# A change to a kernel

A Trainium2 kernel in Tile. Each change is traced through the code before it is run; then its result is given, and at the end why.

## The inputs

From the reference program:

~~~python
D_MODEL = 1024
BATCH = 1
SEQ = 1024
DEPTH = 1
GRID_W = 64
CTX_LEN = 256
ATT_HEADS = 16
ATT_KV_HEADS = 4
ATT_HEAD_DIM = 64
ATT_GROUP = ATT_HEADS // ATT_KV_HEADS
WINDOW = 128
ATT_BLOCK = 128
ROPE_BASE = 10000.0
ATT_SCALE = ATT_HEAD_DIM ** -0.5
ML_HEADS = 4
ML_QK_DIM = 128
ML_V_DIM = 256
ML_CHUNK = 128
D_FF = 2816
CONV_W = 3
EPS = 1e-6
NEG_INF = -1e30
ATT_Q_W = ATT_HEADS * ATT_HEAD_DIM
ATT_KV_W = ATT_KV_HEADS * ATT_HEAD_DIM
ML_QK_W = ML_HEADS * ML_QK_DIM
ML_V_W = ML_HEADS * ML_V_DIM
ML_GATE_W = 2 * 2 * ML_HEADS
IN_SPLITS = (ATT_Q_W, ATT_KV_W, ATT_KV_W, ML_QK_W, ML_QK_W, ML_V_W, ML_V_W, ML_GATE_W, D_MODEL, D_MODEL)
IN_W = ATT_Q_W + 2 * ATT_KV_W + 2 * ML_QK_W + 2 * ML_V_W + ML_GATE_W + 2 * D_MODEL
kernel_name = "hybrid_mlstm_swa_dit_layer"
_drawn_inputs = setup_inputs
def setup_inputs(seed: int = 0) -> dict:
    key = jax.random.key(seed)
    ks = jax.random.split(key, 24)
    f32 = jnp.float32
    def nrm(k, shape, scale):
        return jax.random.normal(k, shape, f32) * scale
    gate_offset = jnp.array([0.0, 3.0], f32).reshape(1, 1, 2, 1)
    return {
        "x": nrm(ks[0], (BATCH, SEQ, D_MODEL), 1.0),
        "c": nrm(ks[1], (BATCH, D_MODEL), 1.0),
        "ctx": nrm(ks[2], (BATCH, CTX_LEN, D_MODEL), 1.0),
        "c_ctx": nrm(ks[3], (D_MODEL,), 1.0),
        "w_mod": nrm(ks[4], (DEPTH, D_MODEL, 6 * D_MODEL), 0.5 * D_MODEL ** -0.5),
        "b_mod": nrm(ks[5], (DEPTH, 6 * D_MODEL), 0.02),
        "norm1_w": 1.0 + nrm(ks[6], (DEPTH, D_MODEL), 0.02),
        "w_in": nrm(ks[7], (DEPTH, D_MODEL, IN_W), D_MODEL ** -0.5),
        "q_norm_w": 1.0 + nrm(ks[8], (DEPTH, ATT_HEAD_DIM), 0.02),
        "k_norm_w": 1.0 + nrm(ks[9], (DEPTH, ATT_HEAD_DIM), 0.02),
        "attn_sink": nrm(ks[10], (DEPTH, ATT_HEADS), 0.5),
        "ml_gate_b": gate_offset + nrm(ks[11], (DEPTH, 2, 2, ML_HEADS), 0.3),
        "ml_norm_w": 1.0 + nrm(ks[12], (DEPTH, ML_V_W), 0.02),
        "w_branch_att": nrm(ks[13], (DEPTH, ATT_Q_W, D_MODEL), ATT_Q_W ** -0.5),
        "w_branch_ml": nrm(ks[14], (DEPTH, ML_V_W, D_MODEL), ML_V_W ** -0.5),
        "w_out": nrm(ks[15], (DEPTH, D_MODEL, D_MODEL), D_MODEL ** -0.5),
        "norm2_w": 1.0 + nrm(ks[16], (DEPTH, D_MODEL), 0.02),
        "w_up": nrm(ks[17], (DEPTH, D_MODEL, 2 * D_FF), D_MODEL ** -0.5),
        "conv_w": nrm(ks[18], (DEPTH, CONV_W, 2 * D_FF), CONV_W ** -0.5),
        "conv_b": nrm(ks[19], (DEPTH, 2 * D_FF), 0.02),
        "w_down": nrm(ks[20], (DEPTH, D_FF, D_MODEL), D_FF ** -0.5),
    }
def setup_inputs(seed=0):
    import zlib
    import numpy as np
    out = dict(_drawn_inputs(seed))
    spreads = {}
    factors = {'ctx': 4.151,
     'b_mod': 2.872,
     'norm1_w': 8.0,
     'q_norm_w': 8.0,
     'k_norm_w': 8.0,
     'attn_sink': 8.0,
     'ml_norm_w': 33.067,
     'norm2_w': 8.0,
     'conv_b': 8.0}
    for name, (base, spread) in spreads.items():
        noise = np.random.default_rng([zlib.crc32(name.encode()), seed]).standard_normal(out[name].shape)
        drawn = base * np.exp(spread * noise) if base else spread * noise
        out[name] = jnp.asarray(drawn.astype(out[name].dtype))
    for name, factor in factors.items():
        out[name] = (out[name] * factor).astype(out[name].dtype)
    return out
~~~

## The kernel

This version passes the check below. Parts that the changes do not touch are left out, as marked.

~~~python
import math
from contextlib import ExitStack, nullcontext
import concourse.bass as bass
import concourse.tile as tile
from concourse import mybir
from concourse._compat import with_exitstack
F32 = mybir.dt.float32
F32R = mybir.dt.float32r
AF = mybir.ActivationFunctionType
ALU = mybir.AluOpType
AX = mybir.AxisListType
PSUM = bass.MemoryType.PSUM
DRAM = bass.MemoryType.DRAM
P = 128
D = 1024
L = 1024
NCTX = 256
NT = NCTX + L
KT = D // P
NB = L // P
NCB = NCTX // P
NBLK = NT // P
HD = 64
# ... lines 24 to 33 left out
class Ctx:
    pass
def copy_act(nc, out, in_, scale=1.0):
    return nc.scalar.activation(out, in_, AF.Copy, scale=scale)
def split_from(nc, hi, lo, src, both=False):
# ... lines 39 to 41 left out
class Weights:
    def __init__(self, nc, tc, ctx, width, bufs, raw_bufs, name):
        self.nc = nc
        self.W = width
        self.name = name
        self.n = 0
        self.rp = ctx.enter_context(tc.tile_pool(name=f"{name}_raw", bufs=raw_bufs, reuse_waits="tile"))
        self.hp = ctx.enter_context(tc.tile_pool(name=f"{name}_h", bufs=bufs, reuse_waits="tile"))
        self.lp = ctx.enter_context(tc.tile_pool(name=f"{name}_l", bufs=bufs, reuse_waits="tile"))
    def pair(self, src, n, block=None):
# ... lines 52 to 59 left out
        h, lo = self.halves(i, n)
        self.last = split_from(nc, h, lo, raw)
        return h, lo
    def halves(self, i, n):
        h = self.hp.tile([P, 2, self.W], F32R, tag="h", name=f"{self.name}h{i}")[:, :, :n]
        lo = self.lp.tile([P, 2, self.W], F32R, tag="l", name=f"{self.name}l{i}")[:, :, :n]
        return h, lo
    def load(self, src, n, block=None):
        out = []
        for k2 in range(KT // 2):
            h, lo = self.pair(src[:, 2 * k2 : 2 * k2 + 2, :], n, block)
            for j in range(2):
                out.append((h[:, j], lo[:, j]))
        return out
def mm3(nc, ps, lhs, rhs, ls, rs, start=True, stop=True):
# ... lines 75 to 81 left out
def sl(a, n):
    return slice(a, a + n)
@with_exitstack
def layer_kernel(ctx: ExitStack, tc: tile.TileContext, A: dict, out: bass.AP, dbg=None):
    nc = tc.nc
    dbg = dbg or {}
    cp = ctx.enter_context(tc.tile_pool(name="cp", bufs=1, reuse_waits="tile"))
    dr = ctx.enter_context(tc.tile_pool(name="dr", bufs=1, space=DRAM, reuse_waits="tile"))
    ident = cp.tile([P, P], F32, name="ident")
    nc.sync.dma_start(ident, A["ident"])
# ... lines 92 to 98 left out
    V_C, V_N1, V_N2, V_BM, V_CB, V_CW = 0, 16, 24, 32, 80, 124
    mods = cp.tile([P, 4, KT], F32, name="mods")
    m2 = cp.tile([P, 3, KT], F32, name="m2")
    g_d = [dr.tile([1, D], F32, name=f"g{i}_d") for i in range(2)]
# ... lines 103 to 111 stand in the diff
    hL = [hp.tile([P, L], F32R, name=f"hL{k}") for k in range(KT)]
    hT = list(zip(hH, hL))
    gtile = hp.tile([P, NBLK, 16], F32, name="gtile")
    gb = hp.tile([P, 16], F32, name="gb")
    def mm_tile(name):
        return ps1.tile([P, 512], F32, tag="mm", name=name)
# ... lines 118 to 133 stand in the diff
        at = attention_setup(E, st)
        stage_startup(E, at)
        if "hT" in dbg:
            for k in range(KT):
# ... lines 138 to 143 stand in the diff
    if "sga" in dbg:
        dump(nc, tc, sga_d, dbg["sga"])
        dump(nc, tc, sgm_d, dbg["sgm"])
    if dbg.get("stop") in ("hT", "att"):
        ph1.close()
        psx.close()
        return
    with ExitStack() as st:
        stage_mlstm(E, st)
    if "mlT" in dbg:
        dump(nc, tc, mlT_d, dbg["mlT"])
    ph1.close()
    if dbg.get("stop") == "ml":
        psx.close()
        return
    with ExitStack() as st:
        stage_tail(E, st)
    psx.close()
def dump(nc, tc, src, dst):
    with tc.tile_pool(name="dump", bufs=2, reuse_waits="tile") as dp:
# ... lines 164 to 168 left out
    E.wmod = pool.tile([P, 512], F32, tag="wmod", name=f"wmb{n}", bufs=1)
    E.nc.sync.dma_start(E.wmod, E.A["w_modB"][n // KT][:, n % KT])
def mod_product(E, pool, n, last):
# ... lines 172 to 174 left out
        E.macc = pool.tile([P, 512], F32, tag="macc", name=f"macc{i}", bufs=1)
        E.maccs[i] = E.macc
# ... lines 177 to 183 left out
    if n + 1 < last:
        mod_load(E, pool, n + 1)
def mod_row(E, pool, i, bank=None, row=None):
    nc, q, o, acc = E.nc, i // 2, i % 2 * 4, E.maccs[i]
    ps = E.tp_tile(f"ms{i}") if bank is None else bank
    for j in range(4):
        nc.tensor.matmul(ps[:, j : j + 1], acc[:, j * P : (j + 1) * P], E.expo[:, 0:1], start=True, stop=True)
    b0 = 32 + (2 + q) * KT + o
    nc.vector.scalar_tensor_tensor(
        E.m2[:, q % 3, o : o + 4], ps[:, :4], -2.0, E.vecT[:, b0 : b0 + 4], op0=ALU.mult, op1=ALU.add
    )
    if i in (1, 7):
        pg = E.tp_tile(f"gT{q}") if bank is None else bank[:, P:]
        nc.tensor.transpose(pg[:KT, :P], E.m2[:, 0], E.ident)
        row = (pool.tile([P, 512], F32, tag="wmod", name=f"grow{q}", bufs=1) if row is None else row)[:KT, :P]
        nc.vector.tensor_copy(row, pg[:KT, :P])
        nc.sync.dma_start(E.g_d[q // 3].rearrange("o (k c) -> (o k) c", c=P), row)
def attention_setup(E, st):
# ... lines 202 to 209 stand in the diff
    TA = [ap.tile([P, NB, HD], F32, name=f"TA{i}") for i in range(2)]
    TB = [ap.tile([P, NB, HD], F32, name=f"TB{i}") for i in range(2)]
    def constants():
        nc.sync.dma_start(qw[:, 0], A["q_norm_w"].to_broadcast([P, HD]))
        nc.sync.dma_start(qw[:, 1], A["k_norm_w"].to_broadcast([P, HD]))
    def tables(cs):
# ... lines 216 to 223 stand in the diff
            w1 = qw[:, i, None, 0:32].to_broadcast([P, NB, 32])
            w2 = qw[:, i, None, 32:64].to_broadcast([P, NB, 32])
            nc.gpsimd.tensor_tensor(TA[i][:, :, 0:32], cosb, w1, op=ALU.mult)
            nc.gpsimd.tensor_tensor(TA[i][:, :, 32:64], cosb, w2, op=ALU.mult)
            nc.vector.scalar_tensor_tensor(TB[i][:, :, 0:32], sinb, -1.0, w2, op0=ALU.mult, op1=ALU.mult)
            nc.gpsimd.tensor_tensor(TB[i][:, :, 32:64], sinb, w1, op=ALU.mult)
# ... lines 230 to 236 stand in the diff
    mm_tile, tp_tile, s_tile, wts = E.mm_tile, E.tp_tile, E.s_tile, E.wts
    H = KT // 2
    with ExitStack() as st:
        sp = st.enter_context(tc.tile_pool(name="st1", bufs=1, reuse_waits="tile"))
        wp = st.enter_context(tc.tile_pool(name="stw", bufs=2, reuse_waits="tile"))
        xp = st.enter_context(tc.tile_pool(name="stx", bufs=11, reuse_waits="tile"))
        def block(name):
            return xp.tile([P, D], F32, tag="x", name=name)
        rows = sp.tile([P, 2, P], F32, name="vrows")
        nc.sync.dma_start(rows, A["vecs"].rearrange("(a p) c -> p a c", p=P))
        pv = tp_tile("pv")
        for a in range(2):
            nc.tensor.transpose(pv[:, a * P : (a + 1) * P], rows[:, a], ident)
# ... lines 250 to 254 left out
        ss = sp.tile([P, NBLK], F32, name="ss")
        rs = sp.tile([P, NBLK], F32, name="rs")
        def load(i):
            t = block(f"x{i}")
            src = A["ctx"][i * P : (i + 1) * P] if i < NCB else A["x"][(i - NCB) * P : (i - NCB + 1) * P]
            nc.sync.dma_start(t, src)
            return t
        def norm(i, t, late=None):
            junk = wp.tile([P, D], F32, tag="junk", name=f"xj{i}", bufs=1)
            with ExitStack() as pin:
                if late is not None:
                    pin.enter_context(tc.issue_after(late.ins))
                nc.scalar.activation(junk, t, AF.Square, accum_out=ss[:, i : i + 1])
            nc.gpsimd.tensor_scalar(ss[:, i : i + 1], ss[:, i : i + 1], 1.0 / D, EPS, op0=ALU.mult, op1=ALU.add)
            nc.gpsimd.tensor_tensor(rs[:, i : i + 1], ss[:, i : i + 1], expo[:, 0:1], op=ALU.pow)
            nc.vector.tensor_scalar(t, t, rs[:, i : i + 1], None, op0=ALU.mult)
        pm0 = s_tile("pm0")
        pm = [[pm0[0:2, 0:512], pm0[32:34, 512:1024]], [mm_tile("pm2")[0:2], mm_tile("pm3")[32:34]]]
        bT = vecT[:, 32:48].rearrange("p (s k) -> p s k", s=2)
        def modulation(i):
            mrow = sp.tile([P, 1024], F32, name=f"mrow{i}", tag="mrow")[:2]
            nc.vector.tensor_copy(mrow[:, 0:512], pm[i][0])
            copy_act(nc, mrow[:, 512:1024], pm[i][1])
            pT = tp_tile(f"pmT{i}")
            for j in range(8):
                nc.tensor.transpose(pT[:, 2 * j : 2 * j + 2], mrow[:, j * P : (j + 1) * P], ident[:2, :2])
# ... lines 281 to 293 left out
        def turn_context(k2):
            pt = tp_tile(f"xct{k2}")
# ... lines 296 to 340 left out
        def both(ps, w, n, ks):
# ... lines 342 to 345 left out
        def latent(t, k):
            pt = tp_tile(f"xt{t}_{k}")
            for c in range(4):
                nc.tensor.transpose(pt[:, c * P : (c + 1) * P], X[4 * t + c][:, k * P : (k + 1) * P], ident)
            hi, lo = E.hT[k]
# ... lines 351 to 373 left out
        def context_keys():
            for c in range(NCB):
# ... lines 376 to 384 left out
                with tc.issue_after(behind.ins):
                    nc.vector.tensor_tensor(
                        kv4, ps[:, :256].rearrange("p (h d) -> p h d", d=HD), rstd[:, :, None].to_broadcast([P, NKV, HD]), op=ALU.mult
                    )
                nc.vector.tensor_tensor(kv4, kv4, at.qw[:, 1, None, :].to_broadcast([P, NKV, HD]), op=ALU.mult)
                kk, kl = k_stack(kf, NKV, f"c{c}")
                for src, dst in ((kk, at.KcA), (kl, at.KcB)):
                    pt = tp_tile(f"kct{c}")
                    for h in range(NKV):
                        nc.tensor.transpose(pt[:, h * P : (h + 1) * P], src[:, h * P : (h + 1) * P], ident)
                    copy_act(nc, dst[:, :, c * P : (c + 1) * P], pt.rearrange("p (h t) -> p h t", h=NKV))
        cs = sp.tile([P, NB, HD], F32, name="cs")
        for i in range(4):
            if i % 2:
                ps2 = s_tile(f"cx{i}")
                pcx = [ps2[:, c * 512 : (c + 1) * 512] for c in range(NCB)]
            else:
                pcx = [mm_tile(f"cx{i}_{c}") for c in range(NCB)]
            w = []
            for k in range(0, KT, 2):
                h, lo = wts.pair(A["w_cx"][i][:, k : k + 2, :], 388, block)
                w += [(h[:, j], lo[:, j]) for j in range(2)]
                both(pcx, w + [None] * (KT - len(w)), 388, (k,))
# ... lines 408 to 411 left out
            if i == 2:
                at.tables(cs)
            if i == 0:
                context_keys()
            for c in range(NCB):
# ... lines 417 to 420 left out
                if mk > 0:
                    copy_act(nc, kvx[:, :mk], ps[:, :mk], scale=DQK ** -0.5)
                    nc.sync.dma_start(E.kx_d[c][:, a : a + mk], kvx[:, :mk])
                if mk < mv:
                    nc.vector.tensor_copy(kvx[:, mk:mv], ps[:, mk:mv])
                    nc.sync.dma_start(E.vx_d[c][:, a + mk - 512 : a + mv - 512], kvx[:, mk:mv])
                if mv < 388:
                    nc.vector.tensor_tensor(E.gtile[:, c], ps[:, mv:388], E.gb, op=ALU.add)
# ... lines 429 to 435 stand in the diff
    pp = st.enter_context(tc.tile_pool(name="atp", bufs=4, reuse_waits="tile"))
    fp = st.enter_context(tc.tile_pool(name="atf", bufs=2, reuse_waits="tile"))
    dp = st.enter_context(tc.tile_pool(name="atm", bufs=1, reuse_waits="tile"))
    G = {}
    S1, S2, S3, S4 = {}, {}, {}, {}
    def proj(g, b):
        if b == 0:
            G[g] = dict(
                w=wts.load(A["w_att0"] if g == 0 else A["w_att"][g - 1], 400 if g == 0 else 384),
                KA=kp.tile([P, L], F32R, tag="KA", name=f"KA{g}"),
                KB=kp.tile([P, L], F32R, tag="KB", name=f"KB{g}"),
                V=kp.tile([P, NB, P], F32R, tag="V", name=f"V{g}"),
            )
        n = f"{g}_{b}"
        ps = mm_tile(f"pq{n}")
        wn = 400 if g == 0 else 384
        mm3(nc, ps[:, :wn], hT, G[g]["w"], sl(b * P, P), sl(0, wn))
        if g == 0:
            nc.vector.tensor_tensor(E.gtile[:, NCB + b], ps[:, 384:400], E.gb, op=ALU.add)
        V = G[g]["V"]
        copy_act(nc, V[:, b, 0:HD], ps[:, 320:384])
        nc.vector.tensor_tensor(V[:, b, HD:P], ps[:, 320:384], V[:, b, 0:HD].bitcast(F32), op=ALU.subtract)
        sq = wp.tile([P, 320], F32, tag="sq", name=f"sq{n}", bufs=1)
        nc.scalar.activation(sq, ps[:, :320], AF.Square)
        ss = wp.tile([P, 8], F32, tag="ss", name=f"ss{n}", bufs=6)
        nc.vector.tensor_reduce(ss[:, :5], sq.rearrange("p (h d) -> p h d", d=HD), axis=AX.X, op=ALU.add)
        nc.gpsimd.tensor_scalar(ss[:, :5], ss[:, :5], 1.0 / HD, EPS, op0=ALU.mult, op1=ALU.add)
        nc.gpsimd.tensor_tensor(ss[:, :5], ss[:, :5], expo[:, :5], op=ALU.pow)
        nc.gpsimd.tensor_scalar(ss[:, :4], ss[:, :4], -(HD ** -0.5), 1.0, op0=ALU.mult, op1=ALU.mult)
        qf = wp.tile([P, 320], F32, tag="qf", name=f"qf{n}", bufs=2)
        t2 = wp.tile([P, 320], F32, tag="t2", name=f"t2{n}", bufs=2)
        for i, (o, nh) in enumerate(((0, 4), (256, 1))):
            w = nh * HD
            src = ps[:, o : o + w].rearrange("p (h d) -> p h d", d=HD)
            q3 = qf[:, o : o + w].rearrange("p (h d) -> p h d", d=HD)
            t3 = t2[:, o : o + w].rearrange("p (h d) -> p h d", d=HD)
            def tb(T, a, z):
                return T[:, b, None, a:z].to_broadcast([P, nh, z - a])
            nc.vector.tensor_tensor(q3, src, tb(TA[i], 0, 64), op=ALU.mult)
            nc.vector.tensor_tensor(t3[:, :, 0:32], src[:, :, 32:64], tb(TB[i], 0, 32), op=ALU.mult)
            nc.vector.tensor_tensor(t3[:, :, 32:64], src[:, :, 0:32], tb(TB[i], 32, 64), op=ALU.mult)
        nc.gpsimd.tensor_tensor(qf, qf, t2, op=ALU.add)
        S1[(g, b)] = (qf, ss)
    def stacks(g, b):
        n = f"{g}_{b}"
        qf, ss = S1.pop((g, b))
        kf = wp.tile([P, 2, HD], F32, tag="kf", name=f"kf{n}", bufs=2)
        nc.vector.tensor_scalar(kf, qf[:, None, 256:320].to_broadcast([P, 2, HD]), ss[:, 4:5], None, op0=ALU.mult)
        pt = tp_tile(f"qt{n}")
        for i in range(2):
# ... lines 486 to 502 stand in the diff
        n = f"{g}_{b}"
        QT, ss = S2.pop((g, b))
# ... lines 505 to 540 stand in the diff
        Ps, b0, b1 = S3.pop((g, b))
        nk = b1 - b0 + NCB
        po = mm_tile(f"po{n}")
        parts = []
        def values(kb, prior=None):
            ph, plo = parts[kb]
            v = G[g]["V"][:, b0 + kb] if kb < b1 - b0 else Vc[:, kb - (b1 - b0), g]
            with behind(prior):
                nc.tensor.matmul(po, v, ph, start=kb == 0, stop=False)
                nc.tensor.matmul(po, v, plo, start=False, stop=kb == nk - 1)
# ... lines 551 to 557 stand in the diff
            parts.append((ph, plo))
            if kb >= 2:
                values(kb - 2)
        values(nk - 2)
        values(nk - 1, FILL.products(6))
        o2 = wp.tile([HD, 512], F32, tag="o2", name=f"o2{n}", bufs=1)
        copy_act(nc, o2, po[HD:P])
        nc.vector.tensor_tensor(o2, po[0:HD], o2, op=ALU.add)
        nc.sync.dma_start(
            attT_d[g * 256 : (g + 1) * 256, b * P : (b + 1) * P].rearrange("(h d) t -> d h t", d=HD),
# ... lines 568 to 570 left out
    def behind(prior):
        return nullcontext() if prior is None else tc.issue_after(prior.ins)
    class Filler:
        def __init__(self):
            self.todo = []
        def products(self, n, prior=None):
            last = None
            while self.todo and n:
                with behind(prior):
                    last = self.todo.pop(0)()
                n -= 1
            return last
    FILL = Filler()
    FILL.tile = None
    def filler(n):
# ... lines 586 to 595 left out
        ps = E.fl_tile(f"g{c}_{t}")
        ts = sl(t * 512, 512)
# ... lines 598 to 600 left out
        FILL.todo = [one(i, w, x) for i, (w, x) in enumerate(todo)]
        FILL.tile = c, t, ps
    def filled():
        if not FILL.todo and FILL.tile is None:
            return
        FILL.products(len(FILL.todo))
        c, t, ps = FILL.tile
        FILL.tile = None
        o = fp.tile([P, 512], F32, tag="fo", name=f"fo{c}_{t}", bufs=1)
        copy_act(nc, o, ps)
# ... lines 611 to 613 left out
    seq = [(g, b) for g in range(NKV) for b in range(NB)]
# ... lines 615 to 631 left out
        filled()
        if done < 48:
            mod_product(E, dp, done, 48)
            done += 1
# ... lines 636 to 644 stand in the diff
    mlw = mp.tile([P, 2 * MLH], F32, name="mlw")
    nc.sync.dma_start(mlw, A["ml_norm_w"])
    mlmask = mp.tile([P, 2, P], F32, name="mlmask")
    nc.sync.dma_start(mlmask, A["mlmask"])
# ... lines 649 to 669 left out
    def load_kv(h):
        src, w = A["w_ml"][h], []
        for k2 in range(KT // 2):
            if h == 0 or k2 < KT // 2 - 1:
                hi, lo = wts.pair(src[:, 2 * k2 : 2 * k2 + 2, :], 384)
            else:
                hi, lo = wts.halves(f"kv{h}", 384)
                for j in range(2):
                    raw = bp.tile([P, 512], F32, tag="b512", name=f"wr{h}_{j}")[:, :384]
                    nc.sync.dma_start(raw, src[:, 2 * k2 + j, :])
                    E.wkv = split_from(nc, hi[:, j], lo[:, j], raw, both=True)
            w += [(hi[:, j], lo[:, j]) for j in range(2)]
# ... lines 682 to 703 left out
    def proj_q(h):
# ... lines 705 to 707 left out
        for t in range(2):
            ps = mm_tile(f"q{h}_{t}")
            mm3(nc, ps, w, hT, sl(0, DQK), sl(t * 512, 512))
            qh, ql = b512(f"qh{h}_{t}"), b512(f"ql{h}_{t}")
# ... lines 712 to 714 left out
    def trans_k(h):
        kT = []
        for t in range(2):
            pt = tp_tile(f"kT{h}_{t}")
# ... lines 719 to 734 left out
    def gate_math():
        with ExitStack() as s2:
            gp = s2.enter_context(tc.tile_pool(name="gt", bufs=1, reuse_waits="tile"))
# ... lines 738 to 772 left out
            def to_rows(src, name):
                pt = tp_tile(f"gT{name}")
# ... lines 775 to 811 left out
            pd = tp_tile("gdec")
# ... lines 813 to 825 left out
            for i, (nm, src) in enumerate((("g", g), ("wI", wI), ("wK", wK), ("em", em))):
                nc.tensor.transpose(pcs[:, i * P : (i + 1) * P], nat(src, f"gn{nm}"), ident)
# ... lines 828 to 830 left out
            GC.update(u_d=u_d, dec=dec, col=lambda nm, r: call[:, cols[nm] + r : cols[nm] + r + 1])
# ... lines 832 to 851 left out
    def decays(h, pin):
        with pin:
            for i in range(2):
                for d, _ in orders(h):
# ... lines 856 to 858 left out
                    for c in range(4):
                        nc.scalar.activation(u[:, c], u[:, c], AF.Exp, bias=GC["col"]("g", r0 + c))
    EARLY = 2
    def states(h):
        col, ks, VA = GC["col"], H[h]["k"], H[h]["V"]
        Cs = [None, None]
        CHL = [{}, {}]
        def update(d, i, c):
            r = rowidx(d, h, c)
            nm = f"{h}_{d}_{i}"
            kh = wp.tile([P, DQK], F32R, tag="kwh", name=f"kwh{nm}", bufs=3)
            kl = wp.tile([P, DQK], F32R, tag="kwl", name=f"kwl{nm}", bufs=3)
# ... lines 871 to 877 stand in the diff
                nc.vector.tensor_copy(Cs[d], pd[:, :DVA])
            else:
                nc.vector.scalar_tensor_tensor(
                    Cs[d], Cs[d], GC["dec"][:, r : r + 1], pd[:, :DVA], op0=ALU.mult, op1=ALU.add
                )
            if i >= NCB - 1:
                ch = wp.tile([P, DVA], F32R, tag=f"CH{d}", name=f"CH{nm}", bufs=3)
                cl = wp.tile([P, DVA], F32R, tag=f"CL{d}", name=f"CL{nm}", bufs=3)
                split_from(nc, ch, cl, Cs[d])
                CHL[d][i + 1] = (ch, cl)
        for i in range(EARLY):
            for d, order in orders(h):
                update(d, i, order[i])
        H[h].update(update=update, CHL=CHL)
    def core(h):
# ... lines 893 to 895 left out
        VA, CHL, update = hd["V"], hd["CHL"], hd["update"]
        SD = [[None, None], [None, None]]
        pS = []
        for t in range(2):
            pS.append(mm_tile(f"S{h}_{t}"))
            for c in range(4):
                mm3(nc, pS[t][:, c * P : (c + 1) * P], [kT[t]], [qT[t]], sl(c * P, P), sl(c * P, P))
        for t, d in [(i ^ d, d) for i in range(2) for d, _ in orders(h)]:
            Dm = DM.pop((h, t, d))
            nc.vector.tensor_tensor(Dm, pS[t].rearrange("p (c t) -> p c t", c=4)[:, :: (1, -1)[d]], Dm, op=ALU.mult)
            sh, slo = b512(f"sh{h}_{t}_{d}"), b512(f"sl{h}_{t}_{d}")
            split_from(nc, sh, slo, Dm.rearrange("p c t -> p (c t)"))
            SD[d][t] = (sh, slo)
        hf = rp.tile([P, NB, DV], F32, tag="hf", name=f"hf{h}", bufs=1)
        def output(d, i, c, first):
# ... lines 911 to 914 left out
            ps = tp_tile(f"o{nm}")
            mm3(nc, ps[:, :DVA], [SD[d][t]], [VA[c]], sl(o if d == 0 else 3 * P - o, P), sl(0, DVA))
            pi = (E.fl_tile if (i + d) % 2 else tp_tile)(f"i{nm}")
            mm3(nc, pi[:, :DVA], [qT[t]], [CHL[d].pop(i)], sl(o, P), sl(0, DVA))
            num = wp.tile([P, 260], F32, tag="num", name=f"nm{nm}", bufs=3)
            nc.scalar.activation(num[:, :257], pi[:, :257], AF.Copy, scale=col("wI", r))
# ... lines 921 to 941 left out
    def halves(h):
# ... lines 943 to 957 left out
    def turn(h):
        hf = H[h]["hf"]
        for t in halves(h):
            for v in range(2):
                pt = tp_tile(f"mt{h}_{t}_{v}")
# ... lines 963 to 967 left out
    E.sums_d = {n: dr.tile([P, 4, KT // 2, 512], F32, name=f"{n}_d") for n in ("s_ba", "t_at", "s_bm")}
# ... lines 969 to 971 left out
        two = [rp.tile([P, 4, DV], F32, tag="sg", name=f"{n}{i}_{j}", bufs=2) for j in range(2)]
# ... lines 973 to 994 left out
    bp = st.enter_context(tc.tile_pool(name="mlb", bufs=15, reuse_waits="tile"))
    wp = st.enter_context(tc.tile_pool(name="mlw", bufs=2, reuse_waits="tile"))
    rp = st.enter_context(tc.tile_pool(name="mlr", bufs=2, reuse_waits="tile"))
# ... lines 998 to 1021 left out
def stage_tail(E, st):
    nc, tc, A, ident, expo, vecT, dr, out, dbg = E.nc, E.tc, E.A, E.ident, E.expo, E.vecT, E.dr, E.out, E.dbg
    attT_d, mlT_d, sga_d, sgm_d = E.attT_d, E.mlT_d, E.sga_d, E.sgm_d
    mm_tile, tp_tile, s_tile = E.mm_tile, E.tp_tile, E.s_tile
    V_N2, V_BM, V_CB, V_CW = 24, 32, 80, 124
    tp1 = st.enter_context(tc.tile_pool(name="tl1", bufs=1, reuse_waits="tile"))
    sX, sA = ExitStack(), ExitStack()
    left = lambda name, bufs: sX.enter_context(tc.tile_pool(name=name, bufs=bufs, reuse_waits="tile"))
# ... lines 1030 to 1037 left out
    def load_raw(src, nm, ks=range(2)):
# ... lines 1039 to 1044 left out
    def load_w(src, nm, gate=None, ks=range(2), raws=None):
        out = []
        for k4 in ks:
            raw = (raws or load_raw(src, nm, [k4]))[k4]
            for k2 in range(2):
# ... lines 1050 to 1052 left out
                h, lo = op4(f"{nm}h{k4}_{k2}"), op4(f"{nm}l{k4}_{k2}")
# ... lines 1054 to 1060 left out
    mp = sM.enter_context(tc.tile_pool(name="tlm", bufs=1, reuse_waits="tile"))
    gp = sM.enter_context(tc.tile_pool(name="tlg", bufs=1, reuse_waits="tile"))
# ... lines 1063 to 1070 left out
    tiles = [(n, t, c) for n in range(2) for t in range(2) for c in range(4)]
# ... lines 1072 to 1086 left out
    def factors(src, wb, T, S):
        rows = lambda k, t: lambda k0: src[(k + k0) * P : (k + k0 + 2) * P, t].rearrange("(k p) t -> p k t", p=P)
        cols8 = lambda n, k: lambda k0: wb[n][:, k + k0 : k + k0 + 2]
        sums = lambda s, i: lambda k0: s[:, i, k0 : k0 + 2]
# ... lines 1091 to 1145 left out
        got, before = {}, y1
# ... lines 1147 to 1225 left out
    accp = sA.enter_context(tc.tile_pool(name="accp", bufs=8, side="right", reuse_waits="tile"))
# ... lines 1227 to 1232 left out
        ps = mm_tile(f"op{n}_{b}")
# ... lines 1234 to 1252 left out
    def scale(b, dst=None):
# ... lines 1254 to 1261 left out
    def affine(f, pt, k):
        nc.scalar.activation(f, pt, AF.Identity, bias=m2[:, 0, k : k + 1], scale=m2[:, 1, k : k + 1])
    def raw0(k):
        return acc[k // 2][:, (k % 2) * 512 : (k % 2 + 1) * 512]
    def first_half(k0):
        for k in range(k0, k0 + H):
            pt = tp_tile(f"x2t{k}")
            for c in range(4):
                nc.tensor.transpose(pt[:, c * P : (c + 1) * P], xs[c][k // 4][:, (k % 4) * P : (k % 4 + 1) * P], ident)
            affine(raw0(k), pt, k)
            put("b11" if k < H else "b21", k % H, raw0(k))
    RAW, t2r = [[], []], g1b.rearrange("p (k t) -> p k t", k=H)
    cols = slice(0, 256), slice(256, 512)
    sub = lambda o, a, b: nc.vector.tensor_tensor(o, a, b, op=ALU.subtract)
    def pair_sums(g, k, f):
        pt = tp_tile(f"x2p{g}_{k}")
        for i in range(2):
            for c in range(2):
                o = (2 * i + c) * P
                nc.tensor.transpose(pt[:, o : o + P], acc[4 + 2 * g + c][:, (k + i * H) * P : (k + i * H + 1) * P], ident)
        for i in range(2):
            affine(f[:, cols[i]], pt[:, cols[i]], k + i * H)
        RAW[g].append(f)
# ... lines 1285 to 1298 left out
    E.w_early = 3
    def weight_sums(k, a0, a1, b0, b1, eng=None):
        for w, i, o in ((a0, 0, k), (a1, 1, k), (b0, 0, NK + k), (b1, 1, NK + k)):
            (eng or nc.sync).dma_start(w, A["w_dn"][i, :, o])
        sub(a0, a1, a0)
        sub(a1, b1, a1)
        sub(b1, b1, a0)
# ... lines 1306 to 1312 stand in the diff
        lambda tag, n: accp.tile([P, L], F32, tag="a", name=n), B,
    )
    with tc.issue_after(SPLIT["m", 12].ins):
        w = load_w(A["w_o"][0], "wo0")
    raw = load_raw(A["w_o"][1], "wo1")
    for i, b in enumerate((4, 5, 6, 7, 0, 1, 2, 3)):
# ... lines 1319 to 1321 left out
        sq = square(b, 0)
        if 2 <= i < 2 + E.w_early:
            with tc.issue_after(sq.ins):
                weight_sums(i - 2, *[x512(f"w{x}{i - 2}", F32, 5 + i % 2) for x in range(4)], eng=nc.scalar)
# ... lines 1326 to 1334 stand in the diff
    xs = [(x512(f"xna{b}", F32, 4), x512(f"xnb{b}", F32, 4)) for b in range(4)]
    for b in range(4):
        for n in range(2):
            nc.vector.tensor_scalar(xs[b][n], acc[b][:, n * 512 : (n + 1) * 512], RS[b][:, 3:4], None, op0=ALU.mult)
# ... lines 1339 to 1343 left out
    scale(4)
    U.lead(0)
    U.prep_apart(0, lambda n, dt=F32R: x512(n, dt, 1))
    scale(5)
# ... lines 1348 to 1353 left out
    scale(6)
# ... lines 1355 to 1361 left out
    scale(7)
# ... lines 1363 to 1380 left out
    E.__dict__.update(xm_d=xm_d, g2b=g2b, T=T, weight_sums=weight_sums, sA=sA, sX=sX, x512=x512, rawp=rawp, op4=op4, op2=op2, accp=accp, U=U)
    stage_ffn(E, st)
def product(nc, ps, lhs, rhs, start, stop=True):
# ... lines 1384 to 1386 left out
        nc.tensor.matmul(ps, lh, rh, start=start and i == 0, stop=False, skip_group_check=True)
        nc.tensor.matmul(ps, lh, rl, start=False, stop=False, skip_group_check=True)
        nc.tensor.matmul(ps, ll, rh, start=False, stop=stop and i == n - 1, skip_group_check=True)
class Units:
    def __init__(self, nc, src, raw, op4, op2, bank, out, B):
        self.nc, self.src, self.raw, self.op4, self.op2, self.bank, self.out, self.B = nc, src, raw, op4, op2, bank, out, B
# ... lines 1393 to 1453 left out
    def prep2_apart(self, j):
        h, lo = [self.v(self.op4(f"q2{x}{j}")) for x in "hl"]
# ... lines 1456 to 1481 left out
def stage_ffn(E, st):
    nc, tc, A, vecT, dr, out = E.nc, E.tc, E.A, E.vecT, E.dr, E.out
# ... lines 1484 to 1517 left out
    def rows(src, k0, cs):
# ... lines 1519 to 1580 left out
    dx = st.enter_context(tc.tile_pool(name="ffx", bufs=4, side="right", reuse_waits="tile"))
# ... lines 1582 to 1624 left out
    banks = {}
    ix = 0
    for p in range(7):
        ps = banks[p] = banks[p - 2] if p in (2, 5, 6) else (yb if p % 2 else xb)(p)
# ... lines 1629 to 1676 left out
def host_arrays(inp):
# ... lines 1678 to 1683 left out
    a["ctx"] = f["ctx"][0]
    a["ident"] = np.eye(P, dtype=np.float32)
    a["vecs"] = np.concatenate(
# ... lines 1687 to 1692 left out
    a["w_modA"] = np.stack([pk(np.concatenate([wm[:, i * 512 : i * 512 + 512], wm[:, 1024 + i * 512 : 1536 + i * 512]], axis=1)) for i in range(2)])
    a["w_modB"] = np.stack([pk(wm[:, 2048 + q * 512 : 2560 + q * 512]) for q in range(8)])
# ... lines 1695 to 1699 left out
    cat = lambda *w: pk(np.concatenate(w, axis=1))
    qkv = [(aq[:, g * 256 : (g + 1) * 256], ak[:, g * 64 : (g + 1) * 64], av[:, g * 64 : (g + 1) * 64]) for g in range(4)]
    a["w_att0"] = cat(*qkv[0], mg)
    a["w_att"] = np.stack([cat(*qkv[g]) for g in range(1, 4)])
    cx = np.concatenate([mk, mv, mg], axis=1)
    a["w_cx"] = np.stack([pk(cx[:, i * 388 : (i + 1) * 388]) for i in range(4)])
    kv = [(mk[:, h * 128 : (h + 1) * 128], mv[:, h * 256 : (h + 1) * 256]) for h in range(4)]
    a["w_ml"] = np.stack([cat(*kv[h]) for h in range(4)])
    a["w_mlqo"] = np.stack([cat(mq[:, h * 128 : (h + 1) * 128], mo[:, h * 256 : (h + 1) * 256]) for h in range(4)])
    a["w_g"] = np.stack([pk(w[:, c * P : (c + 1) * P]) for w in (ga, gm) for c in range(8)])
    def halves(w):
        return np.stack([pk(w[:, :512]), pk(w[:, 512:])])
    a["w_ba"], a["w_bm"], a["w_o"] = halves(f["w_branch_att"][0]), halves(f["w_branch_ml"][0]), halves(f["w_out"][0])
    wu = f["w_up"][0]
    a["w_up"] = np.stack(
        [cat(wu[:, u * P : (u + 1) * P], wu[:, DFF + u * P : DFF + (u + 1) * P]) for u in range(NFC)]
    )
    a["w_dn"] = halves(f["w_down"][0])
    a["q_norm_w"], a["k_norm_w"], a["sink"] = f["q_norm_w"], f["k_norm_w"], f["attn_sink"]
    a["gate_b"] = f["ml_gate_b"].reshape(1, 16)
    a["ml_norm_w"] = f["ml_norm_w"].reshape(8, P).T
    t = np.arange(L)
    inv = (np.float32(10000.0) ** (-np.arange(16, dtype=np.float32) / np.float32(16))).astype(np.float32)
    row, colp = (t // 64).astype(np.float32), (t % 64).astype(np.float32)
    ang = np.concatenate([row[:, None] * inv, colp[:, None] * inv], axis=1).astype(np.float32)
    a["rope"] = np.concatenate([np.cos(ang), np.sin(ang)], axis=1).astype(np.float32)
    i = np.arange(P)
# ... lines 1727 to 1734 stand in the diff
    return {k: np.ascontiguousarray(v) for k, v in a.items()}
def kernel(**inputs):
    import numpy as np
    import concourse.bacc as bacc
# ... lines 1739 to 1741 left out
    A = {
# ... lines 1743 to 1750 left out
~~~

## The check

Each version is built for the chip and then run in the instruction-level simulator with its race detector on. The run must end, and the outputs must be finite and agree with the reference within bounds. A version can fail by a data race, a semaphore race, a deadlock, NaN or inf, wrong values, a read of memory that it has not written, or a refusal by the build. The simulator fills memory that was never written with NaN and refuses most reads of bytes that still belong to an earlier tile. Tile gives a tile its slot at its first write; tiles of one tag take their slots in the order in which the code first writes them, while other ready work may be reordered; a deadlock over slots is found when the kernel is built.

## Change 1, to the kernel above

~~~diff
--- before.py
+++ after.py
@@ -103,9 +103,18 @@
     sil = cp.tile([P, KT, 2], F32, name="sil")
     psx = ExitStack()
     ps1 = psx.enter_context(tc.tile_pool(name="ps_mm", bufs=2, space=PSUM, reuse_waits="tile"))
-    pst = psx.enter_context(tc.tile_pool(name="ps_tp", bufs=3, space=PSUM, reuse_waits="tile"))
+    pst = psx.enter_context(tc.tile_pool(name="ps_tp", bufs=2, space=PSUM, reuse_waits="tile"))
     psx_s = ExitStack()
-    pss = psx_s.enter_context(tc.tile_pool(name="ps_s", bufs=1, space=PSUM, reuse_waits="tile"))
+    psx.callback(psx_s.close)
+    PS = Ctx()
+    def banks(tag, n, bufs, third):
+        psx_s.close()
+        pool = psx_s.enter_context(tc.tile_pool(name=f"ps_{tag}", bufs=bufs, space=PSUM, reuse_waits="tile"))
+        setattr(PS, tag, lambda name: pool.tile([P, n], F32, tag=tag, name=name))
+        PS.third, PS.turn = None, 0
+        if third:
+            PS.third = psx_s.enter_context(tc.tile_pool(name=f"ps_{tag}t", bufs=1, space=PSUM, reuse_waits="tile"))
+    banks("s", 1024, 1, True)
     ph1 = ExitStack()
     hp = ph1.enter_context(tc.tile_pool(name="hTp", bufs=1, reuse_waits="tile"))
     hH = [hp.tile([P, L], F32R, name=f"hH{k}") for k in range(KT)]
@@ -118,16 +127,19 @@
     def fl_tile(name):
         return ps1.tile([P, 512], F32, tag="fl", name=name, bufs=1)
     def tp_tile(name):
+        PS.turn += 1
+        if PS.third is not None and PS.turn % 3 == 0:
+            return PS.third.tile([P, 512], F32, tag="tq", name=name)
         return pst.tile([P, 512], F32, tag="tp", name=name)
     def s_tile(name):
-        return pss.tile([P, 1024], F32, tag="s", name=name)
+        return PS.s(name)
     kx_d = dr.tile([NCB, P, MLH * DQK], F32, name="kx_d")
     vx_d = dr.tile([NCB, P, MLH * DV], F32, name="vx_d")
     E = Ctx()
     E.__dict__.update(
         nc=nc, tc=tc, A=A, ident=ident, expo=expo, vecT=vecT, mods=mods, m2=m2, g_d=g_d, maccs={}, hT=hT, gtile=gtile, gb=gb, dr=dr, out=out,
         attT_d=attT_d, mlT_d=mlT_d, sga_d=sga_d, sgm_d=sgm_d, kx_d=kx_d, vx_d=vx_d, sil3=sil, sil=sil[:, :, 0], dbg=dbg,
-        mm_tile=mm_tile, fl_tile=fl_tile, tp_tile=tp_tile, s_tile=s_tile, psx_s=psx_s,
+        mm_tile=mm_tile, fl_tile=fl_tile, tp_tile=tp_tile, s_tile=s_tile, banks=banks, PS=PS,
     )
     E.wts = Weights(nc, tc, ph1, 400, 5, 2, "w1")
     with ExitStack() as st:
@@ -138,6 +150,7 @@
                 nc.sync.dma_start(dbg["hT"][0, k * P : (k + 1) * P], hH[k].bitcast(F32))
                 nc.sync.dma_start(dbg["hT"][1, k * P : (k + 1) * P], hL[k].bitcast(F32))
         if dbg.get("stop") != "hT":
+            banks("s", 1536, 1, False)
             stage_attention(E, st, at)
     if "attT" in dbg:
         dump(nc, tc, attT_d, dbg["attT"])
@@ -202,8 +215,7 @@
     nc, tc, A = E.nc, E.tc, E.A
     ap = st.enter_context(tc.tile_pool(name="at1", bufs=1, reuse_waits="tile"))
     at = Ctx()
-    maskA = ap.tile([P, 640], F32, name="maskA")
-    mask7 = ap.tile([P, 512], F32, name="mask7")
+    mask = ap.tile([P, 7 * P], F32, name="mask")
     nsink = ap.tile([P, 16], F32, name="nsink")
     sink = ap.tile([P, 16], F32, name="sink")
     qw = ap.tile([P, 2, HD], F32, name="qw")
@@ -216,8 +228,7 @@
         nc.sync.dma_start(cs, A["rope"].rearrange("(b p) c -> p b c", p=P))
         nc.sync.dma_start(sink, A["sink"].to_broadcast([P, 16]))
         nc.sync.dma_start(E.gb, A["gate_b"].to_broadcast([P, 16]))
-        nc.sync.dma_start(maskA, A["maskA"])
-        nc.sync.dma_start(mask7, A["mask7"])
+        nc.sync.dma_start(mask, A["mask"])
         nc.gpsimd.tensor_scalar(nsink, sink, -1.0, 1.0, op0=ALU.mult, op1=ALU.mult)
         cosb, sinb = cs[:, :, 0:32], cs[:, :, 32:64]
         for i in range(2):
@@ -230,7 +241,7 @@
     KcA = ap.tile([P, NKV, NCTX], F32R, name="KcA")
     KcB = ap.tile([P, NKV, NCTX], F32R, name="KcB")
     Vc = ap.tile([P, NCB, NKV, P], F32R, name="Vc")
-    at.__dict__.update(maskA=maskA, mask7=mask7, nsink=nsink, sink=sink, qw=qw, TA=TA, TB=TB, KcA=KcA, KcB=KcB, Vc=Vc, constants=constants, tables=tables)
+    at.__dict__.update(mask=mask, nsink=nsink, sink=sink, qw=qw, TA=TA, TB=TB, KcA=KcA, KcB=KcB, Vc=Vc, constants=constants, tables=tables)
     return at
 def stage_startup(E, at):
     nc, tc, A, ident, expo, vecT, mods = E.nc, E.tc, E.A, E.ident, E.expo, E.vecT, E.mods
@@ -429,7 +440,7 @@
 def stage_attention(E, st, at):
     nc, tc, A, ident, expo, hT, wts, vecT = E.nc, E.tc, E.A, E.ident, E.expo, E.hT, E.wts, E.vecT
     mm_tile, tp_tile, s_tile, attT_d = E.mm_tile, E.tp_tile, E.s_tile, E.attT_d
-    maskA, mask7, nsink, sink, TA, TB = at.maskA, at.mask7, at.nsink, at.sink, at.TA, at.TB
+    mask, nsink, sink, TA, TB = at.mask, at.nsink, at.sink, at.TA, at.TB
     KcA, KcB, Vc = at.KcA, at.KcB, at.Vc
     kp = st.enter_context(tc.tile_pool(name="atk", bufs=2, reuse_waits="tile"))
     wp = st.enter_context(tc.tile_pool(name="atw", bufs=2, reuse_waits="tile"))
@@ -486,17 +497,10 @@
             nc.tensor.transpose(pt[:, i * P : (i + 1) * P], qf[:, i * P : (i + 1) * P], ident)
         nc.tensor.transpose(pt[:, 256:384], kf.rearrange("p r d -> p (r d)"), ident)
         QT = wp.tile([P, 512], F32R, tag="QT", name=f"QT{n}", bufs=3)
-        Q4 = QT.rearrange("p (i r t) -> p r i t", i=2, r=2)
-        pq = pt[:, 0:256].rearrange("p (i t) -> p i t", i=2)
-        halves = slice(0, HD), slice(HD, P)
-        for r in range(2):
-            hi, lo = halves[r], halves[1 - r]
-            copy_act(nc, Q4[hi, r], pq[hi])
+        copy_act(nc, QT[:, 0:256], pt[:, 0:256])
         ts = sl(b * P, P)
         copy_act(nc, G[g]["KA"][:, ts], pt[:, 256:384])
-        for r in range(2):
-            hi, lo = halves[r], halves[1 - r]
-            nc.vector.tensor_tensor(Q4[lo, r], pq[hi], Q4[hi, r].bitcast(F32), op=ALU.subtract)
+        nc.vector.tensor_tensor(QT[:, 256:512], pt[:, 0:256], QT[:, 0:256].bitcast(F32), op=ALU.subtract)
         nc.vector.tensor_tensor(G[g]["KB"][:, ts], pt[:, 256:384], G[g]["KA"][:, ts].bitcast(F32), op=ALU.subtract)
         S2[(g, b)] = (QT, ss)
     def scores(g, b):
@@ -505,36 +509,56 @@
         b0, b1 = max(b - 1, 0), min(b + 2, NB)
         nl = (b1 - b0) * P
         W = nl + NCTX
-        off = 512 - nl
-        mask = maskA[:, 128:640] if b == 0 else (mask7 if b == NB - 1 else maskA)
+        lat = sl(b0 * P, nl)
         KA, KB = G[g]["KA"], G[g]["KB"]
+        if b == 0:
+            places = ((0, nl, 384), (1024, 1024 + nl, 384))
+        elif b == NB - 1:
+            places = ((NCTX, 0, 0), (1024 + NCTX, 1024, 0))
+        else:
+            places = ((512 - nl, 512, 256), (1024, 1024 - NCTX, 0))
         st4 = wp.tile([P, 16], F32, tag="st", name=f"st{n}", bufs=4)
         Ps, prior = [], None
-        for h in range(4):
-            ps = s_tile(f"s{n}_{h}")
-            q = QT[:, h * P : (h + 1) * P]
+        for i in range(2):
+            ps = s_tile(f"s{n}_{i}")
+            work = []
+            for r, (al, ac, _) in enumerate(places):
+                rows = sl(r * HD, HD)
+                qh, ql = QT[rows, sl(i * P, P)], QT[rows, sl(256 + i * P, P)]
+                both = []
+                for at_, w, (ka, kb) in (
+                    (al, nl, (KA[rows, lat], KB[rows, lat])),
+                    (ac, NCTX, (KcA[rows, g], KcB[rows, g])),
+                ):
+                    both.append([(ps[:, at_ : at_ + w], q, k) for q, k in ((qh, ka), (ql, ka), (qh, kb))])
+                if r == 0 and nl == 384:
+                    both.reverse()
+                work.append(both[0] + both[1])
             with behind(prior):
-                nc.tensor.matmul(ps[:, off:512], q, KA[:, b0 * P : b1 * P], start=True, stop=False)
-                nc.tensor.matmul(ps[:, off:512], q, KB[:, b0 * P : b1 * P], start=False, stop=True)
-                nc.tensor.matmul(ps[:, 512 : 512 + NCTX], q, KcA[:, g], start=True, stop=False)
-                last = nc.tensor.matmul(ps[:, 512 : 512 + NCTX], q, KcB[:, g], start=False, stop=True)
-            prior = FILL.products(6) if h in (0, 1, 2) else None
-            pm = pp.tile([P, 640], F32, tag="P", name=f"P{n}_{h}", bufs=8)
-            hh = 4 * g + h
-            nc.vector.tensor_tensor_reduce(
-                pm[:, :W], ps[:, off : off + W], mask[:, :W], scale=ss[:, h : h + 1], scalar=nsink[:, hh : hh + 1],
-                op0=ALU.add, op1=ALU.min, accum_out=st4[:, h : h + 1],
-            )
-            nc.scalar.activation(
-                pm[:, :W], pm[:, :W], AF.Exp, bias=st4[:, h : h + 1], scale=-1.0, accum_out=st4[:, 4 + h : 5 + h]
-            )
-            Ps.append(pm)
+                for j in range(6):
+                    for r in range(2):
+                        o, q, k = work[r][j]
+                        nc.tensor.matmul(o, q, k, start=j % 3 == 0, stop=j % 3 == 2)
+            prior = FILL.products(12) if i == 0 else None
+            for r, (al, ac, m) in enumerate(places):
+                h = 2 * i + r
+                a = min(al, ac)
+                pm = pp.tile([P, 640], F32, tag="P", name=f"P{n}_{h}", bufs=8)
+                hh = 4 * g + h
+                nc.vector.tensor_tensor_reduce(
+                    pm[:, :W], ps[:, a : a + W], mask[:, m : m + W], scale=ss[:, h : h + 1], scalar=nsink[:, hh : hh + 1],
+                    op0=ALU.add, op1=ALU.min, accum_out=st4[:, h : h + 1],
+                )
+                nc.scalar.activation(
+                    pm[:, :W], pm[:, :W], AF.Exp, bias=st4[:, h : h + 1], scale=-1.0, accum_out=st4[:, 4 + h : 5 + h]
+                )
+                Ps.append((pm, 0 if al < ac else NCTX, 0 if ac < al else nl))
         nc.vector.tensor_tensor(st4[:, 8:12], st4[:, 0:4], sink[:, 4 * g : 4 * g + 4], op=ALU.add)
         nc.scalar.activation(st4[:, 8:12], st4[:, 8:12], AF.Exp)
         nc.vector.tensor_tensor(st4[:, 8:12], st4[:, 8:12], st4[:, 4:8], op=ALU.add)
         nc.vector.reciprocal(st4[:, 12:16], st4[:, 8:12])
         for h in range(4):
-            nc.gpsimd.tensor_scalar(Ps[h][:, :W], Ps[h][:, :W], st4[:, 12 + h : 13 + h], 1.0, op0=ALU.mult, op1=ALU.mult)
+            nc.gpsimd.tensor_scalar(Ps[h][0][:, :W], Ps[h][0][:, :W], st4[:, 12 + h : 13 + h], 1.0, op0=ALU.mult, op1=ALU.mult)
         S3[(g, b)] = (Ps, b0, b1)
     def pv(g, b):
         n = f"{g}_{b}"
@@ -551,7 +575,9 @@
         for kb in range(nk):
             pt = tp_tile(f"pt{n}_{kb}")
             for h in range(4):
-                turned = nc.tensor.transpose(pt[:, h * P : (h + 1) * P], Ps[h][:, kb * P : (kb + 1) * P], ident)
+                p, lat, ctx = Ps[h]
+                at_ = lat + kb * P if kb < b1 - b0 else ctx + (kb - (b1 - b0)) * P
+                nc.tensor.transpose(pt[:, h * P : (h + 1) * P], p[:, at_ : at_ + P], ident)
             ph = pp.tile([P, 512], F32R, tag="ph", name=f"ph{n}_{kb}", bufs=3)
             plo = pp.tile([P, 512], F32R, tag="pl", name=f"pl{n}_{kb}", bufs=3)
             split_from(nc, ph, plo, pt)
@@ -636,9 +662,8 @@
 def stage_mlstm(E, st):
     nc, tc, A, ident, expo, hT, wts, dr = E.nc, E.tc, E.A, E.ident, E.expo, E.hT, E.wts, E.dr
     mm_tile, tp_tile, s_tile, mlT_d, gtile = E.mm_tile, E.tp_tile, E.s_tile, E.mlT_d, E.gtile
-    E.psx_s.close()
-    psd = E.psx_s.enter_context(tc.tile_pool(name="ps_d", bufs=2, space=PSUM, reuse_waits="tile"))
-    E.d_tile = lambda name: psd.tile([P, 512], F32, tag="d", name=name)
+    E.banks("d", 512, 2, True)
+    E.d_tile = E.PS.d
     mp = st.enter_context(tc.tile_pool(name="ml1", bufs=1, reuse_waits="tile"))
     kp = st.enter_context(tc.tile_pool(name="mlk", bufs=13, reuse_waits="tile"))
     vp = st.enter_context(tc.tile_pool(name="mlv", bufs=13, reuse_waits="tile"))
@@ -871,7 +896,7 @@
             wk = col("wK", r)
             E.kw = nc.gpsimd.tensor_scalar(kh, ks[c], wk, 1.0, op0=ALU.mult, op1=ALU.mult)
             nc.vector.scalar_tensor_tensor(kl, ks[c], wk, kh.bitcast(F32), op0=ALU.mult, op1=ALU.subtract)
-            pd = psd.tile([P, 512], F32, tag="d", name=f"dC{nm}")
+            pd = E.d_tile(f"dC{nm}")
             mm3(nc, pd[:, :DVA], [(kh, kl)], [VA[c]], sl(0, P), sl(0, DVA))
             if i == 0:
                 Cs[d] = wp.tile([P, DVA], F32, tag=f"C{d}", name=f"C{nm}", bufs=1)
@@ -1306,7 +1331,6 @@
         sub(b0, b0, b1)
         for i, o in enumerate((a0, b1, a1, b0)):
             nc.sync.dma_start(T[:, i, k], o)
-    psc = E.psx_s
     U = Units(
         nc, lambda j: A["w_up"][j], lambda n: rawp.tile([P, KT, 256], F32, tag="raw", name=n), op4, op2,
         lambda tag, n: dict(A=mm_tile, F=E.fl_tile, B=tp_tile, C=lambda n: E.c_tile(n))[tag](n),
@@ -1326,9 +1350,8 @@
     norm_factors()
     with tc.issue_after(held.ins):
         w = load_w(A["w_o"][1], "wo1", g1b[:, 512:1024], raws=raw)
-    E.psx_s.close()
-    psc = st.enter_context(tc.tile_pool(name="ps_c", bufs=2, space=PSUM, reuse_waits="tile"))
-    E.c_tile = lambda n: psc.tile([P, 512], F32, tag="C", name=n)
+    E.banks("c", 512, 2, True)
+    E.c_tile = E.PS.c
     for b in range(4):
         project(1, b, w)
         square(b)
@@ -1727,8 +1750,7 @@
     prev = np.where(i[None, :] >= i[:, None], 0.0, NEG)
     nxt = np.where(i[None, :] <= i[:, None], 0.0, NEG)
     z = np.zeros((P, P))
-    a["maskA"] = np.concatenate([prev, z, nxt, z, z], axis=1).astype(np.float32)
-    a["mask7"] = np.concatenate([prev, z, z, z], axis=1).astype(np.float32)
+    a["mask"] = np.concatenate([z, z, prev, z, nxt, z, z], axis=1).astype(np.float32)
     fw = np.where(i[:, None] <= i[None, :], 0.0, NEG)
     bw = np.where(i[:, None] >= i[None, :], 0.0, NEG)
     a["mlmask"] = np.stack([fw, bw], axis=1).astype(np.float32)
~~~

### Trace

1. The hunks, in order.
- Pools: `ps_tp` goes from 3 to 2 bufs. `banks` reopens a stage pool plus an optional one-bank pool.
- `tp_tile` sends every third call to tag `tq`. `s_tile` calls `PS.s`.
- `banks("s", 1536, 1, False)` runs before attention.
- `maskA` and `mask7` become one `mask` of [128, 896] (allocation, DMA, names, host).
- `stacks`: `QT` holds high parts in columns 0:256 and low parts in 256:512.
- `scores`: two heads share one 1536-column PSUM tile, with 64-row matmuls.
- `pv` reads `Ps` by offsets.
- mLSTM and tail use `banks("d", ...)` and `banks("c", ...)`; `psc` goes.

2. PSUM totals. `ps_mm` holds `mm` (2 banks) and `fl` (1), `ps_tp` holds 2, so 5 are fixed. Startup adds `s` of 1024 columns (2) and `tq` (1): 8. Attention adds 1536 columns (3): 8. mLSTM and tail add 2 + 1: 8. The old total was 3 + 3 + 2 = 8, so every stage fits. Each `banks` call closes `psx_s` first, and `psx.callback(psx_s.close)` closes the last pair before `ps_tp`. `s_tile` looks up `PS.s` at call time, so the local alias reaches the new pool.

3. Transpose slots. Outside attention two `tp` slots and one `tq` slot give three banks, every third call going to `tq`. Can two live tiles need one slot? Calls three apart share `tq`; `tp` calls now reuse after two `tp` tiles. In `output`, `ps` and `pi` are at most two tiles at once. In attention only two slots exist. `qt` in `stacks` is read by two copies and two subtracts that need only `QT`, `KA`, `KB` slots. `pt` in `pv` is released by `split_from`, which needs a free `ph` and `pl` slot; from kb = 3 on `values(kb - 3)`, written earlier in code, frees one. No cycle there. The tail's uses of bank B in `Units` are left out.

4. `stacks` operands. `pt[:, 0:256]` holds heads 2i (partitions 0:64) and 2i+1 (64:128) in column block i. The copy writes `QT[:, 0:256]` on all 128 partitions. The subtract has one PSUM input and one SBUF input, all starting at partition 0, and writes `QT[:, 256:512]`. All of `QT` is written before `scores`. `kf` broadcasts the key twice, so `KA` and `KB` carry it on both halves, and `rows` = 0:64 or 64:128 finds it in either. For `KcA` the stacking comes from `k_stack`, whose lines are left out; the old full-height product against a (hi, lo) stack needed the same key part on both halves of `KcA` and `KcB`.

5. Arithmetic. Each group is qh·ka + ql·ka + qh·kb. The old four-term sum also held ql·kb, a product of two rounding residues. That term is second order in the rounding step, and `product` drops the same term by design. Both operands start at partition r·64, so the tile position matches.

6. Placement, banks 0 = 0:512, 1 = 512:1024, 2 = 1024:1536.
- b = 0: nl = 256, W = 512. r0: latent 0:256, context 256:512 (bank 0). r1: 1024:1280, 1280:1536 (bank 2).
- b = 7: b0 = 6, b1 = 8, nl = 256. r0: context 0:256, latent 256:512. r1: context 1024:1280, latent 1280:1536.
- b = 3: nl = 384, W = 640. r0: latent 128:512 (bank 0), context 512:768 (bank 1). r1: context 768:1024 (bank 1), latent 1024:1408 (bank 2).
No output crosses a bank. Every read `ps[:, a : a + W]` covers written columns only: 128:768 and 768:1408 in the middle case.

7. Masks, with blocks [z, z, prev, z, nxt, z, z]. b = 0, m = 384: z, nxt, z, z for own block, next block, context. b = 7, m = 0: z, z, prev, z for context, previous, own. Middle r0, m = 256 to 896: prev, z, nxt, z, z. Middle r1, m = 0 to 640: z, z, prev, z, nxt. All match the column order. The `Ps` offsets follow: latent first gives (0, nl), context first gives (256, 0), which is what `at_` in `pv` uses.

8. Written-bits. Does a `start=True` clear an open group? For b = 0 and 7 each bank has one row half, whose second group starts at j = 3 after its first ends at j = 2; only bits are cleared, data stays. For the middle case `both.reverse()` gives r0 the order context, latent; r1 has latent, context. Issue order: j = 0..2 alternate bank 1 (r0) and bank 2 (r1); j = 3..5 alternate bank 0 (r0) and bank 1 (r1). In bank 1 the r0 group ends at j = 2 and the r1 group starts at j = 3. The start clears bits over finished data at 512:768 and writes 768:1024. Values survive.

9. Row tiles in one bank. In the middle case bank 1 is written by rows 0:64 (j = 0..2) and by rows 64:128 (j = 3..5), on all four quadrants. What orders them? The sequence is r0 j2 (bank 1), r1 j2 (bank 2), r0 j3 (bank 0), r1 j3 (bank 1), all in one tile `ps`, at disjoint columns, with no semaphore and only queue order. The Trainium skill, PSUM — Partial Sum Buffer, states that different row tiles may not access one bank at once, that software must synchronise them, and that such writes raise the collision error. The Trainium skill, TensorE: Matmul & The Clock Gate, states that matmuls in distinct row groups run concurrently, starting a few nanoseconds apart; starts and ends are in order, but that does not bar overlap.

10. Does the spacing close step 9? Between the two bank 1 writes sit r1 j2 and r0 j3. One may argue that r1 j3 follows r1 j2 on its own rows, and r1 j2 ends after r0 j2. That rests on same-row matmuls not overlapping, yet the same page describes the drain of one matmul overlapping the fill of the next. The spacing is timing, not a wait. `behind(prior)` adds only queue order and precedes the whole group. The pair stays without a synchronising edge, first at g = 0, b = 1, i = 0. At b = 0 the halves use banks 0 and 2 and are apart.

11. Remaining places. VectorE reads of `ps` touch bank 1 for both r, one engine, ordered after the matmuls by bank tracking. `FILL.products(12)` plus 6 in `pv` still sum to 24 with `filled()` taking the rest; the old count was 18 + 6, the new is 12 + 6, and `FILL.products(len(FILL.todo))` drains six. The removed name `turned` has no printed reader. SBUF shrinks by 256 columns of mask.

12. Weighing. Space, masks, offsets and written-bits all close. A slot deadlock from the thinner `tp` pool is possible only in unprinted code. The one open item is bank 1 of `s`, written from two row tiles with queue order alone. The forecast is a PSUM bank conflict reported at the first middle block, with a real chance that the interleaving is accepted as sufficient.

Verdict before the run: it fails with a data race (chance of passing: 42 in 100).

### Result

The version failed with a data race.

~~~text
PsumBankConflict: PSUM bank conflict (core 0): PE WRITE(s0_1_0_1606) and the earlier PE WRITE(s0_1_0_1606) both use PSUM bank 6, partitions 0-31, and nothing orders them: the earlier instruction is PE instruction #691 and engine PE is only synchronized with PE instructions through #650. PSUM collision: two Tensor Engine matmuls from different row tiles (stationary operands at SBUF partitions 0 and 64, tiling mode 64x128) write the same PSUM bank quadrant (partitions 0-127 and 0-127) without ordering. The PE array runs different row tiles of one tiling mode concurrently; on trn2 this is NRT error 1004 (PSUM_COLLISION) at 4 or more fp32 columns per matmul and silently wrong sums at 1-2 columns.
Prior Instruction I-1611 :  PE Matmult out=[dt.float32@s0_1_0_1606_set+512:[[1536, 128], [1, 256]]] in=[dt.float32r@KcB_130_set:[[1024, 64], [1, 256]], dt.float32r@QT0_1_1357_set:[[512, 64], [1, 128]]] start_tensor_calc=False stop_tensor_calc=True tile_size=(64, 128) tile_position=(0, 0) 
Current Instruction I-1614 :  PE Matmult out=[dt.float32@s0_1_0_1606_set+768:[[1536, 128], [1, 256]]] in=[dt.float32r@KcA_129_set+65536:[[1024, 64], [1, 256]], dt.float32r@QT0_1_1357_set+32768:[[512, 64], [1, 128]]] start_tensor_calc=True stop_tensor_calc=False tile_size=(64, 128) tile_position=(64, 0) 
~~~

## Trying a fix

Step 9 found this fault. In `s0_1_0` the current I-1614, on rows 64, writes columns 768:1024 of bank 6. The prior I-1611, on rows 0, wrote 512:768 there as PE #691, and PE is synchronized only through #650. A repair can supply a completion wait between them.

~~~diff
--- before.py
+++ after.py
@@ -537,9 +537,12 @@
             with behind(prior):
                 for j in range(6):
-                    for r in range(2):
+                    for r in range(2 if nl < 384 or j < 3 else 1):
                         o, q, k = work[r][j]
                         nc.tensor.matmul(o, q, k, start=j % 3 == 0, stop=j % 3 == 2)
             prior = FILL.products(12) if i == 0 else None
             for r, (al, ac, m) in enumerate(places):
+                if r == 1 and nl == 384:
+                    for j, (o, q, k) in enumerate(work[1][3:]):
+                        nc.tensor.matmul(o, q, k, start=j == 0, stop=j == 2)
                 h = 2 * i + r
                 a = min(al, ac)
~~~

In middle blocks the upper rows write only the third bank beside the lower rows. Their context group now follows the VectorE read of 128:768, which waits for the lower rows; bank tracking makes TensorE wait for that read before it writes 768:1024. Edge blocks keep separate banks. Space and product counts do not change. The risks are an edge dropped for disjoint columns and a second fault hidden by the first; the build already got past slot allocation, which favours a pass. Chance of passing: 81 in 100.

The patched version passed the check.

The pass confirms that the pair named by the message is now ordered; the patched version was not run on a chip. It cures the fault: the upper rows' context group waits for the VectorE read of the lower rows, which waits for their matmuls. That is somewhat more order than needed, since the wait also covers the lower rows' latent group. Middle blocks give up the interleaving of j = 3..5; edge blocks keep all of it.

## Why change 1 failed

The rule, from the message and the Trainium skill, PSUM — Partial Sum Buffer: different row tiles of one tiling mode must not write one quadrant of a bank without synchronisation, and queue order is not enough. The kernel before the change was safe because its `q` spanned all 128 rows.

By that page a chip raises the collision error if such writes overlap; whether these two would overlap was not run.

The trace in hindsight. Steps 9 and 10 decided it: the first named the shared bank and the pair r0 j2 and r1 j3, and the second placed the first case at g = 0, b = 1, i = 0. Both hold.

The result settles the doubt in step 12: spacing the two writes by two other matmuls is not accepted as ordering. Steps 3 and 4 rested partly on left-out lines (`Units`, `k_stack`). The kernel built, so no slot deadlock arose. The patched version keeps the three-term product of step 5 and stays within bounds.

To carry over. When a change splits matmuls into row tiles, map every output range to its bank and its 32-partition quadrants, and check that no quadrant of a bank receives writes from two row tiles of one tiling mode unless a completion wait or an explicit drain separates them. Disjoint columns and interleaved issue order do not synchronise them.
